# A change to a kernel

A Trainium2 kernel in Tile. Each change is traced through the code before it is run; then its result is given, and at the end why.

## The reference

~~~python
import math
import jax, jax.numpy as jnp
from jax import lax
import numpy as np
D_MODEL = 2048
BATCH = 1
SEQ = 256
DEPTH = 1
N_HEADS = 16
QK_NOPE_DIM = 128
ROPE_DIM = 64
V_HEAD_DIM = 128
Q_LORA_RANK = 512
KV_LORA_RANK = 512
MLA_WIDTH = N_HEADS * V_HEAD_DIM
CONV_WIDTH = D_MODEL
CONV_K = 3
ROPE_THETA = 10000.0
RMS_EPS = 1e-6
BLOCK_Q = 128
IN_SPLIT = [
    Q_LORA_RANK,
    KV_LORA_RANK,
    ROPE_DIM,
    MLA_WIDTH,
    CONV_WIDTH,
    CONV_WIDTH,
    CONV_WIDTH,
    CONV_WIDTH,
    D_MODEL,
    D_MODEL,
]
IN_TOTAL = sum(IN_SPLIT)
kernel_name = "hybrid_mla_shortconv_gated_merge"
def _rmsnorm(x, g):
    xf = x.astype(jnp.float32)
    r = lax.rsqrt(jnp.mean(xf * xf, axis=-1, keepdims=True) + RMS_EPS)
    return (xf * r * g.astype(jnp.float32)).astype(x.dtype)
def _rope_tables(positions):
    inv_freq = ROPE_THETA ** (-jnp.arange(0, ROPE_DIM, 2, dtype=jnp.float32) / ROPE_DIM)
    ang = positions.astype(jnp.float32)[..., None] * inv_freq
    return jnp.cos(ang), jnp.sin(ang)
def _apply_rope(x, cos, sin):
    xf = x.astype(jnp.float32)
    x1, x2 = jnp.split(xf, 2, axis=-1)
    out = jnp.concatenate([x1 * cos - x2 * sin, x1 * sin + x2 * cos], axis=-1)
    return out.astype(x.dtype)
def _causal_mla_attention(q_nope, q_rope, k_nope, k_rope, v):
    b, s, h, _ = q_nope.shape
    nb = s // BLOCK_Q
    scale = 1.0 / math.sqrt(QK_NOPE_DIM + ROPE_DIM)
    qn_blocks = q_nope.reshape(b, nb, BLOCK_Q, h, QK_NOPE_DIM).transpose(1, 0, 2, 3, 4)
    qr_blocks = q_rope.reshape(b, nb, BLOCK_Q, h, ROPE_DIM).transpose(1, 0, 2, 3, 4)
    key_pos = jnp.arange(s, dtype=jnp.int32)
    def one_block(args):
        qn, qr, blk = args
        sc = (jnp.einsum('bqhd,bkhd->bhqk', qn, k_nope)
              + jnp.einsum('bqhr,bkr->bhqk', qr, k_rope)).astype(jnp.float32) * scale
        q_pos = blk * BLOCK_Q + jnp.arange(BLOCK_Q, dtype=jnp.int32)
        mask = key_pos[None, :] <= q_pos[:, None]
        sc = jnp.where(mask[None, None], sc, -jnp.inf)
        p = jax.nn.softmax(sc, axis=-1).astype(v.dtype)
        return jnp.einsum('bhqk,bkhd->bqhd', p, v)
    out = lax.map(one_block, (qn_blocks, qr_blocks, jnp.arange(nb, dtype=jnp.int32)))
    return out.transpose(1, 0, 2, 3, 4).reshape(b, s, h, V_HEAD_DIM)
def setup_inputs(seed: int = 0) -> dict:
    key = jax.random.key(seed)
    ks = jax.random.split(key, 16)
    f32 = jnp.float32
    def w(k, shape, fan_in):
        return jax.random.normal(k, shape, f32) * (fan_in ** -0.5)
    def gain(k, n):
        return 1.0 + 0.02 * jax.random.normal(k, (n,), f32)
    x = jax.random.normal(ks[0], (BATCH, SEQ, D_MODEL), f32)
    start = jax.random.randint(ks[1], (BATCH, 1), 0, 1024, dtype=jnp.int32)
    positions = start + jnp.arange(SEQ, dtype=jnp.int32)[None, :]
    return {
        "x": x,
        "positions": positions,
        "pre_norm_g": gain(ks[2], D_MODEL),
        "w_in": w(ks[3], (D_MODEL, IN_TOTAL), D_MODEL),
        "q_a_norm_g": gain(ks[4], Q_LORA_RANK),
        "w_q_b": w(ks[5], (Q_LORA_RANK, N_HEADS * (QK_NOPE_DIM + ROPE_DIM)), Q_LORA_RANK),
        "kv_a_norm_g": gain(ks[6], KV_LORA_RANK),
        "w_kv_b": w(ks[7], (KV_LORA_RANK, N_HEADS * (QK_NOPE_DIM + V_HEAD_DIM)), KV_LORA_RANK),
        "conv_w": w(ks[8], (CONV_K, CONV_WIDTH), CONV_K),
        "w_o_mla": w(ks[9], (MLA_WIDTH, D_MODEL), MLA_WIDTH),
        "w_o_conv": w(ks[10], (CONV_WIDTH, D_MODEL), CONV_WIDTH),
        "w_out": w(ks[11], (D_MODEL, D_MODEL), D_MODEL),
        "post_norm_g": gain(ks[12], D_MODEL),
    }
def reference(x, positions, pre_norm_g, w_in, q_a_norm_g, w_q_b, kv_a_norm_g, w_kv_b,
              conv_w, w_o_mla, w_o_conv, w_out, post_norm_g):
    b, s, _ = x.shape
    cos, sin = _rope_tables(positions)
    for _layer in range(DEPTH):
        h = _rmsnorm(x, pre_norm_g)
        proj = jnp.einsum('bsd,de->bse', h, w_in)
        cuts = [int(c) for c in np.cumsum(IN_SPLIT)[:-1]]
        (q_a, c_kv, k_rope, z_mla, c_in, b_gate, c_gate, z_conv,
         g_mla, g_conv) = jnp.split(proj, cuts, axis=-1)
        q = jnp.einsum('bsr,re->bse', _rmsnorm(q_a, q_a_norm_g), w_q_b)
        q = q.reshape(b, s, N_HEADS, QK_NOPE_DIM + ROPE_DIM)
        q_nope, q_rope = q[..., :QK_NOPE_DIM], q[..., QK_NOPE_DIM:]
        kv = jnp.einsum('bsr,re->bse', _rmsnorm(c_kv, kv_a_norm_g), w_kv_b)
        kv = kv.reshape(b, s, N_HEADS, QK_NOPE_DIM + V_HEAD_DIM)
        k_nope, v = kv[..., :QK_NOPE_DIM], kv[..., QK_NOPE_DIM:]
        q_rope = _apply_rope(q_rope, cos[:, :, None, :], sin[:, :, None, :])
        k_rope = _apply_rope(k_rope, cos, sin)
        attn = _causal_mla_attention(q_nope, q_rope, k_nope, k_rope, v)
        attn = attn.reshape(b, s, MLA_WIDTH) * jax.nn.silu(z_mla)
        y_mla = jnp.einsum('bse,ed->bsd', attn, w_o_mla)
        u = c_gate * c_in
        u_pad = jnp.pad(u, ((0, 0), (CONV_K - 1, 0), (0, 0)))
        conv = sum(conv_w[k] * u_pad[:, k:k + s] for k in range(CONV_K))
        y_conv = jnp.einsum('bse,ed->bsd', b_gate * conv * jax.nn.silu(z_conv), w_o_conv)
        merged = jax.nn.sigmoid(g_mla) * y_mla + jax.nn.sigmoid(g_conv) * y_conv
        out = jnp.einsum('bsd,de->bse', merged, w_out)
        x = x + _rmsnorm(out, post_norm_g)
    return x
_drawn_inputs = setup_inputs
def setup_inputs(seed=0):
    import zlib
    import numpy as np
    out = dict(_drawn_inputs(seed))
    spreads = {}
    factors = {'q_a_norm_g': 8.0, 'kv_a_norm_g': 8.0, 'post_norm_g': 4.103}
    for name, (base, spread) in spreads.items():
        noise = np.random.default_rng([zlib.crc32(name.encode()), seed]).standard_normal(out[name].shape)
        drawn = base * np.exp(spread * noise) if base else spread * noise
        out[name] = __import__('jax').numpy.asarray(drawn.astype(out[name].dtype))
    for name, factor in factors.items():
        out[name] = (out[name] * factor).astype(out[name].dtype)
    return out
~~~

## The kernel

This version passes the check below. Parts that the changes do not touch are left out, as marked.

~~~python
import math
from contextlib import ExitStack
import numpy as np
import concourse.bass as bass
import concourse.tile as tile
from concourse import mybir
from concourse._compat import with_exitstack
from concourse.masks import make_causal_mask, make_identity
F32 = mybir.dt.float32
F32R = mybir.dt.float32r
I32 = mybir.dt.int32
AF = mybir.ActivationFunctionType
ALU = mybir.AluOpType
PSUM = bass.MemoryType.PSUM
P = 128
S = 256
NT = S // P
D = 2048
KD = D // P
H = 16
# ... lines 21 to 23 left out
R = 512
KR = R // P
HG = 2
NG = H // HG
HV = 4
NV = H // HV
# ... lines 30 to 32 left out
UNIT = 2048
# ... lines 34 to 37 left out
PV = {}
_at = 0
for _name, _n in (
    ("pre_g", KD), ("q_g", KR), ("kv_g", KR),
# ... lines 42 to 49 left out
def _parts_exact(bits, n):
# ... lines 51 to 53 left out
    for _ in range(n):
# ... lines 55 to 63 left out
TERMS = [(w, c) for m, w, c in sorted(_terms, reverse=True) if m > 2.0**-29]
@with_exitstack
def tile_layer(ctx: ExitStack, tc: tile.TileContext, xw, w0, xb, x, pos, pvec, post_g, wc, wz, wcv, wkr, wqk, wqr, wv, cwr, wsq, xf, out):
# ... lines 67 to 79 left out
    dram = ctx.enter_context(tc.tile_pool(name="dram", bufs=1, space=bass.MemoryType.DRAM))
    plan = []
    def add(ap, width=UNIT):
        plan.append((ap, width))
        return len(plan) - 1
    u_qa = [add(xw[i - 3] if i > 2 else None, 2 * XW) for i in range(KD // 2)]
    u_ckv = [add(wc[k]) for k in range(4)]
    u_kr = add(wkr, HALF)
    u_gate, u_head, u_grp = [[0] * 4 for _ in range(NV)], [[0] * 4 for _ in range(H)], {}
    made = {h: [] for h in range(H)}
    for h in range(H):
# ... lines 91 to 95 left out
    for h in range(H):
# ... lines 97 to 101 left out
    for i, j in order:
        if i == "z":
            u_gate[j // 4][j % 4] = add(wz[j // 4, j % 4])
        elif i in ("a", "r", "v"):
            u_grp[i, j] = add({"a": wqk, "r": wqr, "v": wv}[i][j], R if i == "r" else UNIT)
        else:
            u_head[i][j] = add(wcv[i, j])
    u_first = [add(wsq[0, 0, k]) for k in range(2)]
    u_d = [[[None] * 4 for n in range(4)] for c in range(4)]
    for n, c in [(n, c) for n in (2, 3) for c in range(4)]:
        for k in range(4):
            u_d[c][n][k] = add(wsq[n, c, k])
    out_order = [(0, 0), (0, 1), (1, 0), (1, 1), (0, 2), (1, 2), (0, 3), (1, 3)]
    out_order += [(c, k) for c in (2, 3) for k in range(4)]
    u_out = {ck: add(wsq[4, ck[0], ck[1]]) for ck in out_order}
    raws, splits, early = {}, {}, {}
    done = {"raw": 0, "split": 0, "end": u_first[1] + 1}
    def load_raw(i):
        ap, w = plan[i]
        t = early.get(i)
        if t is None:
            t = wpool.tile([P, UNIT], F32, name=f"raw{i}", tag="raw", bufs=3)
        if i == 0:
# ... lines 125 to 130 stand in the diff
            d = nc.sync.dma_start(out=t[:, a:b], in_=piece)
            if i >= u_first[0]:
                tc.keep_in_program_order(d)
        raws[i] = t
        if i == u_qa[5]:
            tc.keep_in_program_order(nc.sync.dma_start(out=tables_pi, in_=pos))
        if i == u_ckv[1]:
            tc.keep_in_program_order(nc.sync.dma_start(out=x_tok, in_=x))
    def split_unit(i):
        t, w = raws.pop(i), plan[i][1]
        parts = []
        if i == u_kr:
            t = t[:, :w].rearrange("p (k c) -> p k c", k=KD)
            for h in range(2):
                both = wpool.tile([P, HALF], F32R, name=f"whi{i}_{h}", tag="whi", bufs=5)
                both = both[:, :].rearrange("p (k j c) -> p k j c", k=KD // 2, j=2)
                ks = slice(h * KD // 2, (h + 1) * KD // 2)
                split_act(both[:, :, 0], both[:, :, 1], t[:, ks])
# ... lines 149 to 151 left out
        if i <= u_qa[-1]:
            hi, lo = (wpool.tile([P, HALF], F32R, name=f"{o}{i}", tag=o, bufs=5) for o in ("whi", "wlo"))
            for j in range(2):
                k, o = 2 * i + j, j * XW
                src = x_first if k == 0 else t[:, o : o + S]
                split_scaled(x_both, src, k)
# ... lines 158 to 160 left out
        for h in range(0, w, HALF):
            n = min(HALF, w - h)
            if u_out[3, 0] <= i < u_out[3, 3]:
                both = spool.tile([P, 2, HALF], F32R, name=f"whl{i}_{h}", tag=LAST[len(last_parts)], bufs=1)
                last_parts.append(both)
                hi, lo = both[:, 0, :], both[:, 1, :]
            else:
                hi = wpool.tile([P, HALF], F32R, name=f"whi{i}_{h}", tag="whi", bufs=5)
                lo = wpool.tile([P, HALF], F32R, name=f"wlo{i}_{h}", tag="wlo", bufs=5)
# ... lines 170 to 172 left out
    def ahead(i, raw=3, split=1):
# ... lines 174 to 176 left out
        while done["split"] < min(i + 1 + split, done["end"]):
            while done["raw"] <= done["split"]:
                load_raw(done["raw"])
                done["raw"] += 1
            split_unit(done["split"])
            done["split"] += 1
    def take(i):
        ahead(i)
        return pieces(splits.pop(i))
    def pieces(parts):
# ... lines 187 to 193 left out
    def product(ps, a, b, first, last, **kw):
        (ah, al), (bh, bl) = a, b
        matmul(ps, ah, bh, start=first, stop=False, **kw)
        matmul(ps, ah, bl, start=False, stop=False, **kw)
        matmul(ps, al, bh, start=False, stop=last, **kw)
    def products(items, **kw):
        for ps, (ah, al), (bh, _), first, _ in items:
            matmul(ps, ah, bh, start=first, stop=False, **kw)
            matmul(ps, al, bh, start=False, stop=False, **kw)
        for ps, (ah, _), (_, bl), _, last in items:
            matmul(ps, ah, bl, start=False, stop=last, **kw)
    def first_parts(blocks):
        for ps, w, both, first, _ in blocks:
            matmul(ps[:, :], w[0], both, start=first, stop=False)
    def second_parts(blocks):
        for ps, w, both, _, last in blocks:
            matmul(ps[:, :S], w[1], both[:, :S], start=False, stop=last)
    def split_act(hi, lo, src, keep=False, later=False):
        a = nc.scalar.activation(hi, src, AF.Copy)
        b = nc.vector.tensor_tensor(lo, src, hi.bitcast(F32), op=ALU.subtract)
        if keep:
            tc.keep_in_program_order(a)
        if keep or later:
# ... lines 217 to 220 left out
    def col(name, k=0):
        o, _ = PV[name]
# ... lines 223 to 232 left out
    for _ in range(8):
# ... lines 234 to 245 left out
    class Both:
        def __init__(self, n):
            self.tiles = [both_tile(n, i) for i in range(4)]
        def __getitem__(self, key):
            p, k, s = key
            return self.tiles[k // 4][p, k % 4, s]
    x_both = Both("x")
    fstack = ctx.enter_context(ExitStack())
    fp = fstack.enter_context(tc.tile_pool(name="fp", bufs=1, side="right"))
    at_f = fp.tile([P, H, S], F32, name="at_f")
    cv_f = fp.tile([P, KD, S], F32, name="cv_f")
# ... lines 257 to 273 left out
    for i, area in enumerate((cv_f[:, :n, :], cv_f[:, n : 2 * n, :], at_f[:, H - n :, :])):
        early[u_qa[3 + i]] = area.rearrange("p k s -> p (k s)")
    def temp(name, shape=(P, S), dt=F32, bufs=2, tag=None):
        tag, n = tag or name.rstrip("0123456789_"), shape[-1]
# ... lines 278 to 280 left out
    def turned(src, via, n, far=None, queue=nc.gpsimd):
        via = via[:, : P * n]
        v = via.rearrange("p (q k x) -> p q k x", q=4, k=n)
        nc.vector.transpose(v.rearrange("p q k x -> p k q x"), src)
        if far is None:
            far = dram.tile([P, P * n], F32, name="far", tag=f"far{n}", bufs=4)[:, :]
        def go():
            f = far.rearrange("(q y) (i m) -> i y q m", q=4, i=4)
            for i in range(4):
                m = via[32 * i : 32 * i + 32, :].rearrange("y (q m) -> y q m", q=4)
                tc.keep_in_program_order(queue.dma_start(out=f[i], in_=m))
        def come(dst):
            tc.keep_in_program_order(queue.dma_start(out=dst, in_=far))
        return go, come
# ... lines 295 to 320 left out
    def input_norm():
# ... lines 322 to 329 left out
        far = dram.tile([NT, S // NT], F32, name="far_r")
        rows_of = rt[:, :].rearrange("(q y) x -> y q x", q=4)
        for t in range(NT):
            tc.keep_in_program_order(
                nc.gpsimd.dma_start(out=far[t, :].rearrange("(q x) -> q x", q=4), in_=rows_of[t])
            )
        return lambda: tc.keep_in_program_order(
            nc.gpsimd.dma_start(out=r_x[:, :], in_=far[:, :].rearrange("t s -> (t s)").unsqueeze(0).to_broadcast([P, S]))
# ... lines 338 to 395 left out
    def rope(src, dst, keep=False):
        a, b = temp("rp_a", bufs=1), temp("rp_b", bufs=1)
        first = nc.vector.tensor_tensor(a[:, :], src, cos_t[:, :], op=ALU.mult)
        if keep:
# ... lines 400 to 404 left out
    def latent_products(pss, k, w, wk):
        cols = [x_both[:, k, o : o + P] for o in (0, P, S, S + P)]
        wh, wl_ = w(wk, R)
        for i, ws, first, last in ((0, wh, True, False), (2, wh, False, False), (0, wl_, False, True)):
            for t in range(NT):
                matmul(
                    pss[t][:, :], cols[i + t], ws, start=first and k == 0, stop=last and k == KD - 1
                )
    def latent_norm(name, pss, then=None):
        f = lat_f[name]
        ss = squares(name, [(pss[t][:, :], f[:, t, :]) for t in range(NT)])
# ... lines 416 to 422 left out
        far = dram.tile([P, NT * R], F32, name=f"far_{name}")
        for t in range(NT):
            nc.scalar.activation(f[:, t, :], pss[t][:, :], AF.Copy, scale=r[:, t : t + 1])
            go, _ = turned(f[:, t, :], temp("cw", (P, 512), bufs=2), 4, far[:, t * R : (t + 1) * R], nc.sync)
            go()
        return lambda: tc.keep_in_program_order(
            nc.sync.dma_start(out=f, in_=far[:, :].rearrange("p (t c) -> p t c", t=NT))
# ... lines 430 to 440 left out
    for i in range(KD // 2):
        ahead(u_qa[i], raw=3 + len(early), split=0)
        if i == 0:
            next(table_parts)
# ... lines 445 to 448 left out
    for i in range(4):
        w = take(u_ckv[i])
        for k4 in range(4):
            latent_products(ps_c, 4 * i + k4, w, k4)
# ... lines 453 to 455 left out
        if i == 3:
            next(table_parts)
            qa_come()
    ahead(u_kr)
    w = splits.pop(u_kr)
    ps = bank("kr")
    for k in range(KD):
        matmul(ps[:, :], w[k // 8][:, k % 8], x_both[:, k, :], start=k == 0, stop=k == KD - 1)
    ckv_come = latent_norm("ckv", ps_c)
    tc.keep_in_program_order(nc.scalar.activation(warm[:, :], mhalf[:, :], AF.Sigmoid))
    next(table_parts)
# ... lines 467 to 474 left out
    def pair(name, shape, bufs=1):
        return [temp(f"{name}_{n}", shape, F32R, bufs, tag=f"{name}_{n}") for n in ("hi", "lo")]
    groups = {}
    def narrow(names, w, j, src, **kw):
        pss = [bank(n, **kw) for n in names]
        blocks = [
            (ps, w((j + i) * KR + k, P), src[:, k, :], k == 0, k == KR - 1)
            for i, ps in enumerate(pss) for k in range(KR)
        ]
        first_parts(blocks)
        def rest():
            second_parts(blocks)
            for ps in pss:
# ... lines 488 to 491 left out
    def group_a(g, together=False):
        w = take(u_grp["a", g])
        q = narrow([f"qn{g}_{j}" for j in range(HG)], w, 0, qa)
        keys = lambda: narrow([f"kn{g}_{j}" for j in range(HG)], w, HG, ckv)
# ... lines 496 to 518 left out
    def group_v(v):
        vv = pair("vv", (P, NT, HV * DV))
        w = take(u_grp["v", v])
        for t in range(NT):
            ps = bank(f"vv{v}_{t}", **({"tag": "cv", "bufs": 2} if v else {}))
            for k in range(KR):
                c = [ckv[:, k, o + t * P : o + (t + 1) * P] for o in (0, S)]
                product(ps[:, :], c, w(k, HV * DV), k == 0, k == KR - 1)
# ... lines 527 to 531 left out
    def finish_all(*steps):
        for g in steps:
            for _ in g:
# ... lines 535 to 550 left out
    def softmax(h, sc, wide_sc, behind):
# ... lines 552 to 579 left out
        go, come = turned(p[:, :], temp("via", (P, 3 * P), bufs=1), 3)
        go()
# ... lines 582 to 587 left out
    def values(h, pt):
# ... lines 589 to 592 left out
        both = o[:, :].rearrange("p (i q) -> p i q", i=2)
        mm = matmul
        mm(both, vv[0][:, 0, vs], pt[:, :, :S], start=True, stop=False)
        yield
        mm(o[:, :S], vv[1][:, 0, vs], pt[:, 0, :S], start=False, stop=False)
        mm(o[:, P:S], vv[1][:, 1, vs], pt[:, 0, S:], start=False, stop=False)
        mm(both[:, :, P:], vv[0][:, 1, vs], pt[:, :, S:], start=False, stop=True)
        at = at_t[:, h // HV, :, :].rearrange("p t (i k x) -> p t i k x", i=4, k=HV)[:, :, :, j, :]
        f = temp("f")
        whole(f[:, :], o)
        nc.vector.tensor_tensor(at, f[:, :].rearrange("p (t i x) -> p t i x", t=NT, i=4), at, op=ALU.mult)
        if j == HV - 1:
            g = h // HV
            tc.keep_in_program_order(
                nc.gpsimd.dma_start(out=far_at[g][:, :], in_=at_f[:, 4 * g : 4 * g + 4, :].rearrange("p k s -> p (k s)"))
            )
    at_t = at_f[:, :, :].rearrange("p (v t k) s -> p v t (k s)", v=NV, t=NT)
    far_at, far_cv, far_m = (
        [dram.tile([P, NT * 512], F32, name=f"far_{n}{g}") for g in range(4)] for n in ("at", "cv", "m")
# ... lines 612 to 621 stand in the diff
        quarter(z_ps["now"], take(u_gate[v][i]), i)
    def gates_done(v):
        for t in range(NT):
            ps, g, r = z_ps["now"][t], at_t[:, v, t, :], r_col[:, t : t + 1]
            nc.scalar.activation(g, ps[:, :], AF.Sigmoid, scale=r)
            now = nc.vector.scalar_tensor_tensor(g, ps[:, :], r, g, op0=ALU.mult, op1=ALU.mult)
            if v == 0:
                tc.keep_in_program_order(now)
    def gates_turn(v, t):
        g = at_t[:, v, t, :]
        go, come = turned(g, temp("cw", (P, 512), bufs=2), 4)
        go()
        return lambda: come(g)
    cv_t = cv_f[:, :, :].rearrange("p (j t k) s -> p j t (k s)", j=4, t=NT)
    cv_ps = {}
    def channels(h, i):
# ... lines 638 to 648 stand in the diff
            ps, r = cv_ps["now"][t], r_col[:, t : t + 1]
            w, u = cv_w[:, t, :], cv_t[:, j, t, :]
            if n == 0:
                nc.scalar.activation(u, ps[:, :], AF.Copy, scale=r)
            elif n == 1:
                nc.vector.scalar_tensor_tensor(u, ps[:, :], r, u, op0=ALU.mult, op1=ALU.mult)
            elif n == 2:
                nc.scalar.activation(w, ps[:, :], AF.Copy, scale=r)
            else:
                g = temp("cg", (P, 512), bufs=1)
                nc.scalar.activation(g[:, :], ps[:, :], AF.Sigmoid, scale=r)
                nc.vector.scalar_tensor_tensor(g[:, :], ps[:, :], r, g[:, :], op0=ALU.mult, op1=ALU.mult)
                nc.vector.tensor_tensor(w, w, g[:, :], op=ALU.mult)
    def channels_join(j, t):
        u, w = cv_t[:, j, t, :], cv_w[:, t, :]
        nc.vector.tensor_tensor(u, u, w, op=ALU.mult)
        via = temp("cw", (P, 512), bufs=2) if t else temp("mv2", (P, 512), bufs=1, tag="mv2x")
        go, _ = turned(u, via, 4, far_cv[j][:, 512 * t : 512 * (t + 1)])
        go()
        return lambda: None
    def taps(j, t):
# ... lines 670 to 680 left out
        def tap(d):
# ... lines 682 to 686 left out
        cws = [tap(d) for d in (1, 2)]
# ... lines 688 to 691 left out
        cw = tap(0)
# ... lines 693 to 697 left out
    KH = KD // 2
    FORMS = ("11", "5", "6", "7", "22", "3", "12")
    far_form = {n: dram.tile([P, KH * 2 * P], F32, name=f"far_form{n}") for n in FORMS}
    def make_forms():
        kq = KH // 2
        for c in range(2):
# ... lines 704 to 713 left out
                    nc.vector.scalar_tensor_tensor(
                        x, x, col("pre_g", KH * i + kq * c + k), r_x[:, :], op0=ALU.mult, op1=ALU.mult
                    )
                yield
            a11, a21 = area[:, 0, :, :P], area[:, 0, :, P:]
            a12, a22 = area[:, 1, :, :P], area[:, 1, :, P:]
            u, w, f7, f3 = (
                cv_f[:, 8 + 2 * i : 10 + 2 * i, :].rearrange("p a (b s) -> p (a b) s", b=2) for i in range(4)
            )
            def tt(o, a, b, op):
                nc.vector.tensor_tensor(o, a, b, op=op)
            def part(n, src, sign=1.0):
                f = early_pool.tile([P, kq, 2, P], F32R, name=f"form{n}_{c}", tag="form", bufs=2)
                hi, lo = f[:, :, 0, :], f[:, :, 1, :]
                nc.scalar.activation(hi, src, AF.Copy, scale=sign)
                if sign == 1.0:
                    nc.vector.tensor_tensor(lo, src, hi.bitcast(F32), op=ALU.subtract)
                else:
# ... lines 732 to 738 stand in the diff
            todo = (
                ("11", a11, 1.0, None), ("22", a22, 1.0, None), ("12", a12, 1.0, (u, a22, a21, ALU.subtract)),
                ("5", u, 1.0, (w, u, a11, ALU.add)), ("6", w, -1.0, (f7, a11, a21, ALU.subtract)),
                ("7", f7, 1.0, (f3, w, a12, ALU.subtract)), ("3", f3, 1.0, None),
            )
            for n, src, sign, following in todo:
                go = part(n, src, sign)
                if following:
                    tt(*following)
                yield
                go()
        while True:
            yield
    form, sums = {}, {}
    def bring_form(n):
        tc.keep_in_program_order(
            nc.sync.dma_start(
                out=form[n][:, :, :, :].rearrange("p k j c -> p (k j c)").bitcast(F32), in_=far_form[n][:, :]
            )
        )
    form_steps = make_forms()
    tap, coming, ps_by_head = None, [], {}
    def arrive():
        coming.pop(0)()
    def score(h, later=False):
        made_here = scores(h)
        def rest():
            ps_by_head[h], come = made_here(later)
            coming.append(come)
        return rest if later else rest()
    def turned_unit(far, both, first, tag=None, queue=nc.sync):
        box = []
        def load():
            name = f"turned_{both.name}{first}"
            if tag:
                t = spool.tile([P, UNIT], F32, name=name, tag=tag, bufs=1)
            else:
                t = wpool.tile([P, UNIT], F32, name=name, tag="raw", bufs=3)
# ... lines 777 to 788 stand in the diff
    class Late(list):
        def __init__(self, name, make):
            list.__init__(self, [None] * 4)
            self.name, self.make = name, make
        def __getitem__(self, i):
            if list.__getitem__(self, i) is None:
# ... lines 795 to 802 stand in the diff
            estack.close()
            lstack.close()
            fleft = main.enter_context(tc.tile_pool(name="fleft", bufs=1, reuse_waits="tile"))
            form["11"] = fleft.tile([P, KH, 2, P], F32R, name="form_11", tag="f11", bufs=1)
            for u in range(2):
                early[u_first[u]] = sums["rt", u] = fleft.tile([P, UNIT], F32, name=f"first_rt{u}", tag=f"rt{u}", bufs=1)
        if at == 0:
            for i in range(4):
                gates(v, i)
                if v == 0 and i == 0:
                    ckv_come()
                elif v == 0 and i == 1:
                    key_rope()
                elif v == 0 and i == 2:
                    latent_split("qa", qa, "q_g")
                elif v and i == 0:
# ... lines 819 to 834 stand in the diff
                arrive()
        if h == 0:
            ahead(u_grp["r", 0])
            for i in first:
                finish_all(make(*i))
# ... lines 840 to 845 stand in the diff
            arrive()
        if at == 0:
            coming.append(gates_turn(v, 0))
        channels(h, 1)
        if at == 0:
            arrive()
            coming.append(gates_turn(v, 1))
        else:
            pt = turn(ps_by_head.pop(h - 1))
        if h == H - 2:
            score(h + 1)
        if at == 2 or h == H - 1:
            next(tap)
        if at == 2:
            arrive()
        if 0 < h < 8:
            next(form_steps)
        channels(h, 2)
# ... lines 864 to 870 stand in the diff
            steps.append(values(h - 1, pt))
        for g in steps:
            next(g)
        if not at:
            arrive()
            if v:
                coming.append(channels_join(v - 1, 0))
        ahead_by_one = at in (0, 2) and h < H - 2
        if ahead_by_one:
            rest = score(h + 1, later=True)
        finish_all(*steps[::-1])
        if h == H - 1:
            pt = turn(ps_by_head.pop(h))
        channels(h, 3)
        if ahead_by_one:
            rest()
        if at == 2 or h == H - 1:
            next(tap)
        while len(coming) > ahead_by_one and h < H - 1:
            arrive()
        if h == H - 1:
            finish_all(values(h, pt))
        if at == 3:
            coming.append(channels_join(v, 1))
        if at == 1:
            tap = taps(v, 1)
            next(tap)
        elif at == 3 and h + 1 < H or h == H - 2:
            tap = taps(v, 0)
            next(tap)
# ... lines 901 to 909 left out
    last_parts = []
    def form_tile(pool, n):
        return pool.tile([P, KH, 2, P], F32R, name=f"form_{n}", tag=f"f{n}", bufs=1)
    def sum_tile(name, tag, u):
        pool = fleft if tag == "rt" else spool
        return pool.tile([P, UNIT], F32, name=name, tag=f"{tag}{u}", bufs=1)
    def first_sums(tag):
        for u in range(2):
            sums[tag, u] = sum_tile(f"first_{tag}{u}", tag, u)
    form["5"] = form_tile(spool, "5")
    first_sums("rb")
    for n in ("3", "12"):
        form[n] = form_tile(spool, n)
    first_sums("rc")
    for n in ("6", "7", "22"):
        form[n] = form_tile(spool, n)
    def wide(name, tag, bufs=1):
        return wides.tile([P, 512], F32, name=name, tag=tag, bufs=bufs)
# ... lines 928 to 935 stand in the diff
    def later(n, fn):
        pending.setdefault(now[0] + n, []).append(fn)
    def unit(load=None, split=None, mm=None, after=None):
        seq.append([load, split, mm, after])
    def plain(i, pss, both, kk, after=None):
        def load():
            if done["raw"] <= i:
                load_raw(i)
                done["raw"] += 1
        def split():
            if done["split"] <= i:
                split_unit(i)
                done["split"] += 1
            return pieces(splits.pop(i))
        def mm(w):
            if kk == 0:
                pss.extend(bank(f"sq{i}_{t}") for t in range(NT))
            products([
                (
                    pss[t][:, :], [both(k)[:, o + t * P : o + (t + 1) * P] for o in (0, S)], w(k - 4 * kk, 512),
                    k == 0, k == KD - 1,
# ... lines 957 to 959 left out
        unit(load, split, mm, after)
    def block(c, n, both, afters, last):
        pss = []
        out = []
        for kk in range(4):
            plain(u_d[c][n][kk], pss, both, kk, (lambda: last(pss)) if kk == 3 else afters.get(kk))
            out.append(seq.pop())
        return out
    met = {}
    def meet(c, t, combine):
        met[c, t] = met.get((c, t), 0) + 1
        if met[c, t] == 2:
            combine(c, t)
    def branch_block(c, both, n, combine):
        sums_of[n, c] = []
        def last(pss):
            for t in range(NT):
                sums_of[n, c].append(pss[t])
                meet((n, c), t, combine)
        return block(c, n, lambda k: both[k // 4][:, k % 4, :], {}, last)
    def weigh(nc_, t):
# ... lines 981 to 987 stand in the diff
            c, t = wanted.pop(0)
            fetched[c, t] = wide(f"m{c}_{t}", "y", 2)
# ... lines 990 to 1001 stand in the diff
        def load(b, k, tag):
            def go():
                t = sums.pop((tag, k % 2)) if (tag, k % 2) in sums else sum_tile(f"b{i}_{b}_{k}", tag, k % 2)
                tc.keep_in_program_order(nc.sync.dma_start(out=t[:, :], in_=wsq[n, c + b, k]))
                raw[b, k] = t
            return go
        def add_by_transfer(dst, b, k):
            tc.keep_in_program_order(nc.gpsimd.dma_start(out=dst[:, :], in_=wsq[n, c + b, k], accum_op=ALU.add))
        def split(name, u, src, plus, then):
            def go():
                if i == 0 and name == "Q1":
                    raw[src] = sums.pop(("rt", u))
                    return pieces(splits.pop(u_first[u]))
                t = raw[src]
                if plus:
                    nc.vector.tensor_tensor(t[:, :], t[:, :], raw[plus][:, :], op=ALU.add)
                out = []
                for h in range(2):
                    hi = wpool.tile([P, HALF], F32R, name=f"shi{i}_{name}{u}_{h}", tag="whi", bufs=5)
                    lo = wpool.tile([P, HALF], F32R, name=f"slo{i}_{name}{u}_{h}", tag="wlo", bufs=5)
                    split_act(hi[:, :], lo[:, :], t[:, h * HALF : (h + 1) * HALF])
                    out.append((hi, lo))
                if then:
                    add_by_transfer(raw[then[0], u], then[1], 2 + u)
                return pieces(out)
            return go
        def mm(b, f, u, first, last):
            tag, bufs = {"X": ("st", 1), "Z": ("cv", 2), "Y": ("o", 1)}[b]
            def go(w):
                if first and u == 0:
                    banks[b] = bank(f"s{b}{i}", tag=tag, bufs=bufs)
                products(
                    [
                        (
                            banks[b][:, :], (form[f][:, k, 0, :], form[f][:, k, 1, :]), w(k - 4 * u, 512),
                            first and k == 0, k == KH - 1,
                        )
                        for k in range(4 * u, 4 * u + 4)
                    ],
                    **({} if first else {"skip_group_check": True}),
                )
            return go
# ... lines 1044 to 1053 left out
        def done_c():
            copy("c", "X")
            later(1, lambda: plus("c", "Z"))
            later(2, lambda: gate("c", 1, 1, -1.0))
# ... lines 1058 to 1060 left out
        def done_z():
            plus("b", "Z")
            later(1, lambda: gate("b", 1, 0, -1.0))
        def done_y():
            plus("a", "Y")
            later(1, lambda: gate("a", 0, 0, 1.0))
        items = [
            ("Q1", (0, 0), None, None, "11", "X", True, False, lambda: copy("a", "X")),
            ("V5", (0, 0), (1, 0), (1, 1), "5", "Z", True, False, None),
            ("V6", (0, 0), (1, 2), (0, 0), "6", "X", False, False, lambda: copy("b", "X")),
            ("V7", (1, 0), None, None, "7", "X", False, False, done_c),
            ("V3", (1, 2), None, None, "3", "Z", False, True, done_z),
            ("V4", (0, 0), None, None, "22", "X", False, True, done_x),
            ("Q2", (0, 2), None, None, "12", "Y", True, True, done_y),
        ]
        out = {}
        for name, (nb, k), p, then, f, b, first, last, after in items:
            out[name] = [
                [
                    None,
                    split(name, u, (nb, k + u), p and (p[0], p[1] + u), then and ((1 if name == "V5" else 0), then[0] if name == "V6" else 1)),
                    mm(b, f, u, first, last), after if u else None,
                ]
                for u in range(2)
            ]
        out["load"] = load
        return out
    ORDER = ("Q1", "V5", "V6", "V7", "V3", "V4", "Q2")
    def interleave(s, after):
        for name in ORDER:
            seq.extend(s[name])
            seq.extend(after.get(name, []))
    make_identity(nc, ident[:, :])
    p = [branch_block(c, at_b, 2, weigh) for c in range(4)]
    v = [branch_block(c, cv_b, 3, merge) for c in range(4)]
    s0, s1, s2, s3 = (paired(i, *a) for i, a in enumerate(((0, 0, weigh), (0, 2, weigh), (1, 0, merge), (1, 2, merge))))
    M_TAGS = ("f7", "f3", "f22", "f12")
# ... lines 1098 to 1109 stand in the diff
    def also(u, fn):
# ... lines 1111 to 1118 stand in the diff
        fetch()
    also(s2["V6"][1], lambda: first_fetches([(0, 1), (0, 0), (1, 0), (1, 1)]))
    also(s3["V6"][1], lambda: first_fetches([(2, 1), (2, 0), (3, 0), (3, 1)]))
    done["end"] = len(plan)
    pos = {id(u): i for i, u in enumerate(seq)}
    at_split = lambda u: max(0, pos[id(u)] - 2)
    raw_units = [u for u in seq if u[0]]
    loads = []
    for i, u in enumerate(raw_units):
        loads.append((at_split(u), at_split(raw_units[i - 3]) + 1 if i > 2 else -1 if i < 2 else 0, u[0]))
    for i in range(len(raw_units), len(raw_units) + 3):
        loads.append((len(seq) + i, at_split(raw_units[i - 3]) + 1, lambda: (load_raw(done["raw"]), done.update(raw=done["raw"] + 1))))
    sets = (s0, s1, s2, s3)
    AHEAD = 8
    for i, q in enumerate(sets):
        for name, b, k, tag, freed in (
            ("Q1", 0, 0, "rt", "V4"), ("V5", 1, 0, "rb", "Q2"), ("V6", 1, 2, "rc", "V3"), ("Q2", 0, 2, "rb", "V7"),
        ):
            for u in range(2):
                if i == 0 and name == "Q1":
                    continue
                need = at_split(q[name][u])
                by = q if name == "Q2" else sets[i - 1] if i else None
                free = at_split(by[freed][u]) + 1 if by else -1
                loads.append((need, max(free, need - AHEAD), q["load"](b, k + u, tag)))
    for name, n in (("V5", "5"), ("V6", "6"), ("V7", "7"), ("V3", "3"), ("V4", "22"), ("Q2", "12")):
        need = pos[id(s0[name][0])]
        loads.append((need - 1, need - AHEAD, lambda n=n: bring_form(n)))
    loads.sort(key=lambda l: (max(l[1], -1), l[0]))
    ns = 0
    ready = {}
    for j in range(-1, len(seq)):
        while loads and loads[0][1] <= j:
            loads.pop(0)[2]()
        if j < 0:
            continue
        while ns < min(j + 3, len(seq)):
            ready[ns] = seq[ns][1]()
            ns += 1
        now[0] = j
        while j + 3 - (done["split"] - u_out[0, 0]) > len(seq) and done["split"] < u_out[0, 0] + 2:
            split_unit(done["split"])
            done["split"] += 1
        w = ready.pop(j)
        if seq[j][2]:
            seq[j][2](w)
        for fn in pending.pop(j, []):
# ... lines 1166 to 1176 stand in the diff
                pss[t][:, :], [m_b[kk][:, k4, o + t * P : o + (t + 1) * P] for o in (0, S)], w(k4, 512),
                kk == 0 and k4 == 0, kk == 3 and k4 == 3,
            )
            for t in ts for k4 in range(4)
        ])
    pss = [[bank(f"out{c}_{t}") for t in range(NT)] for c in range(2)]
    for i, (c, kk) in enumerate(out_order[:4]):
        w = take(u_out[c, kk])
# ... lines 1185 to 1191 stand in the diff
    xr = op.tile([P, NT, D], F32, name="xr")
    og = op.tile([P, NT, D], F32, name="og")
    gb = op.tile([P, D], F32, name="gb")
    nc.scalar.dma_start(out=gb[:, :], in_=post_g.to_broadcast([P, D]))
    def out_block(c, t, ps):
        cs = slice(512 * c, 512 * c + 512)
        junk = op.tile([P, 512], F32, name=f"junk{c}_{t}", tag="junk", bufs=2)
        nc.scalar.activation(junk[:, :], ps[:, :], AF.Square, accum_out=ssq[:, t, c : c + 1])
        if c == 3 and t:
            return ps
        og_now = nc.vector.tensor_tensor(og[:, t, cs], ps[:, :], gb[:, cs], op=ALU.mult)
        if c == 3:
            tc.keep_in_program_order(og_now)
    last = []
    def row_norm(t):
        ss, rr = row_s[t], row_r[t]
        nc.scalar.activation(ss[:, :], ssq[:, t, 3:4], AF.Sqrt, scale=1.0 / D, bias=part[:, t : t + 1])
        tc.keep_in_program_order(nc.vector.reciprocal(rr[:, :], ss[:, :]))
# ... lines 1210 to 1217 left out
        tc.keep_in_program_order(nc.sync.dma_start(out=out[t * P : (t + 1) * P, a:b], in_=src))
# ... lines 1219 to 1243 left out
    for i, (c, kk) in enumerate(out_order[4:6]):
        w = take(u_out[c, kk])
        if i == 0:
            last_m[1]()
        out_products(pss[c], w, kk)
    nc.scalar.dma_start(out=xr[:, :, :], in_=x)
    for c in range(3):
        if c == 2:
            pss.append([bank(f"out{c}_{t}") for t in range(NT)])
        for kk in range(4) if c == 2 else (3,):
            out_products(pss[c], take(u_out[c, kk]), kk)
        for t in range(NT):
            out_block(c, t, pss[c][t])
    nc.vector.reduce_sum(part[:, :], ssq[:, :, :3], axis=mybir.AxisListType.X)
    nc.vector.tensor_scalar(part[:, :], part[:, :], 1.0 / D, EPS, op0=ALU.mult, op1=ALU.add)
    pss = [bank(f"out3_{t}") for t in range(NT)]
    for t in range(NT):
        for kk in range(4):
            if t == 0:
                last.append(take(u_out[3, kk]))
            out_products(pss, last[kk], kk, (t,))
        ps = out_block(3, t, pss[t])
# ... lines 1266 to 1273 left out
def kernel(x, positions, pre_norm_g, w_in, q_a_norm_g, w_q_b, kv_a_norm_g, w_kv_b,
# ... lines 1275 to 1286 left out
    wq = w_q_b.reshape(R, H, DN + DR)
    wkv = w_kv_b.reshape(R, H, DN + DV)
# ... lines 1289 to 1302 left out
    xt = x2.T.reshape(KD, P, S)
    xw = np.concatenate([xt, q_a.reshape(KD, P, R)], axis=2)
    arrays = {
# ... lines 1306 to 1317 left out
        ], axis=1).reshape(H, 4, P, UNIT),
        "wkr": np.ascontiguousarray(k_r.reshape(KD, P, DR).transpose(1, 0, 2)).reshape(P, KD * DR),
# ... lines 1320 to 1327 left out
        "xf": xt.reshape(2, KD // 2, P, S).transpose(0, 2, 1, 3).reshape(2, P, UNIT),
# ... lines 1329 to 1341 left out
~~~

## The check

Each version is built for the chip and then run in the instruction-level simulator with its race detector on. The run must end, and the outputs must be finite and agree with the reference within bounds. A version can fail by a data race, a semaphore race, a deadlock, NaN or inf, wrong values, a read of memory that it has not written, or a refusal by the build. The simulator fills memory that was never written with NaN and refuses most reads of bytes that still belong to an earlier tile. Tile gives a tile its slot at its first write; tiles of one tag take their slots in the order in which the code first writes them, while other ready work may be reordered; a deadlock over slots is found when the kernel is built.

## Change 1, to the kernel above

~~~diff
--- before.py
+++ after.py
@@ -125,6 +125,8 @@
             pieces = [(S, XW, w0), (XW, 2 * XW, xb[0])]
         elif i in (1, 2):
             pieces = [(j * XW, (j + 1) * XW, xb[2 * i - 1 + j]) for j in range(2)]
+        elif i in u_first:
+            pieces = []
         else:
             pieces = [(0, w, ap)]
         for a, b, piece in pieces:
@@ -612,10 +614,11 @@
     )
     z_ps = {}
     def quarter(pss, w, i):
-        products([
-            (pss[t][:, :], [x_both[:, k, o + t * P : o + (t + 1) * P] for o in (0, S)], w(k - 4 * i, 512), k == 0, k == KD - 1)
-            for t in range(NT) for k in range(4 * i, 4 * i + 4)
-        ])
+        for t in range(NT):
+            for k4 in range(4):
+                k = 4 * i + k4
+                a = [x_both[:, k, o + t * P : o + (t + 1) * P] for o in (0, S)]
+                product(pss[t][:, :], a, w(k4, 512), k == 0, k == KD - 1)
     def gates(v, i):
         if i == 0:
             z_ps["now"] = [bank(f"z{v}_{t}") for t in range(NT)]
@@ -638,11 +641,12 @@
         if i == 0:
             cv_ps["now"] = [bank(f"cv{h}_{t}", tag="cv", bufs=2) for t in range(NT)]
         quarter(cv_ps["now"], take(u_head[h][i]), i)
+        if h == H - 2 and i in (0, 2):
+            u = u_first[i // 2]
+            tc.keep_in_program_order(nc.sync.dma_start(out=early[u][:, :], in_=plan[u][0]))
         if i == 3:
             if h == H - 1:
-                at_u[0][0]()
                 ahead(u_first[0])
-                at_u[0][1]()
             channels_done(*divmod(h, 4))
     def channels_done(j, n):
         for t in range(NT):
@@ -732,7 +736,7 @@
                     nc.vector.scalar_tensor_tensor(lo, src, sign, hi.bitcast(F32), op0=ALU.mult, op1=ALU.subtract)
                 w = kq * 2 * P
                 return lambda: tc.keep_in_program_order(
-                    nc.gpsimd.dma_start(
+                    nc.sync.dma_start(
                         out=far_form[n][:, c * w : (c + 1) * w], in_=f[:, :, :, :].rearrange("p k j c -> p (k j c)").bitcast(F32)
                     )
                 )
@@ -777,12 +781,13 @@
             for i, f in enumerate(far):
                 tc.keep_in_program_order(queue.dma_start(out=t[:, i * 1024 : (i + 1) * 1024], in_=f[:, :]))
             box.append(t)
-        def split():
-            for i in range(len(far)):
+        def split(i):
+            def go():
                 for t in range(NT):
                     o = i * 1024 + t * 512
                     split_turned(box[0][:, o : o + 512], both[first + i], t)
-        return [load, split, None, None]
+            return go
+        return [[load if i == 0 else None, split(i), None, None] for i in range(len(far))]
     def split_turned(src, both, t):
         ts, lo = slice(t * P, (t + 1) * P), slice(t * P + S, (t + 1) * P + S)
         split_act(quarters(both[:, :, ts]), quarters(both[:, :, lo]), by_rows(src, 4))
@@ -795,8 +800,8 @@
                 self[i] = self.make(i)
             return list.__getitem__(self, i)
     at_b, cv_b = (Late(n, lambda i, n=n: both_tile(n, i)) for n in ("at", "cv"))
-    at_u = [turned_unit(far_at[a:b], at_b, a) for a, b in ((0, 2), (2, 3), (3, 4))]
-    cv_u = [turned_unit(far_cv[a:b], cv_b, a) for a, b in ((0, 2), (2, 4))]
+    at_u = [u for a, b in ((0, 2), (2, 3), (3, 4)) for u in turned_unit(far_at[a:b], at_b, a)]
+    cv_u = [u for a, b in ((0, 2), (2, 4)) for u in turned_unit(far_cv[a:b], cv_b, a)]
     for h in range(H):
         v, at = divmod(h, HV)
         if h == H - 2:
@@ -819,16 +824,15 @@
                     arrive()
                 elif v and i == 1:
                     pt = turn(ps_by_head.pop(h - 1))
-                    next(tap)
                 elif v and i == 2:
                     o = values(h - 1, pt)
                     next(o)
                     finish_all(make("v", v))
                     score(h)
                     finish_all(o)
-            if v:
-                next(tap)
-            else:
+                elif v and i == 3:
+                    next(tap)
+            if not v:
                 latent_split("ckv", ckv, "kv_g")
             gates_done(v)
             if v:
@@ -840,6 +844,8 @@
         if at == 2:
             score(h)
         channels(h, 0)
+        if v and at == 0:
+            next(tap)
         if h == 0:
             score(h)
         if at in (1, 3) and h < H - 1:
@@ -864,7 +870,7 @@
         if h < 8:
             next(form_steps)
             next(form_steps)
-        if h == H - 2:
+        if h == H - 1:
             bring_form("11")
         steps = [make(*i, *([at == 3] if i[0] == "a" else [])) for i in made[h]]
         if at:
@@ -928,8 +934,7 @@
     kept = {}
     def keep(key, t):
         kept[key] = dram.tile([P, 512], F32, name="kept_" + "_".join(map(str, key)))
-        queue = nc.gpsimd if key[0] == "m" else nc.scalar
-        tc.keep_in_program_order(queue.dma_start(out=kept[key][:, :], in_=t[:, :]))
+        tc.keep_in_program_order(nc.sync.dma_start(out=kept[key][:, :], in_=t[:, :]))
     def again(key, t):
         tc.keep_in_program_order(nc.gpsimd.dma_start(out=t[:, :], in_=kept[key][:, :]))
     seq, pending, now = [], {}, [0]
@@ -981,7 +986,7 @@
         n, c = nc_
         g = gate_of[n, c, t]
         nc.vector.tensor_tensor(g[:, :], sums_of[n, c][t][:, :], g[:, :], op=ALU.mult)
-        keep(("m", c, t), g)
+        later(1, lambda: keep(("m", c, t), g))
     fetched, wanted = {}, []
     def fetch():
         if wanted:
@@ -990,12 +995,14 @@
             again(("m", c, t), fetched[c, t])
     def merge(nc_, t):
         n, c = nc_
+        if (c, t) not in fetched:
+            fetch()
         g, m = gate_of[n, c, t], fetched.pop((c, t))
         nc.vector.tensor_tensor(g[:, :], sums_of[n, c][t][:, :], g[:, :], op=ALU.mult)
         nc.vector.tensor_tensor(m[:, :], m[:, :], g[:, :], op=ALU.add)
-        go, _ = turned(m[:, :], g[:, :], 4, far_m[c][:, 512 * t : 512 * (t + 1)])
-        go()
-        fetch()
+        go, _ = turned(m[:, :], g[:, :], 4, far_m[c][:, 512 * t : 512 * (t + 1)], nc.sync)
+        later(1, go)
+        later(1, fetch)
     sums_of, gate_of = {}, {}
     def paired(i, n, c, combine):
         banks, raw, res = {}, {}, {}
@@ -1098,12 +1105,12 @@
     m_b = Late("m", lambda i: spool.tile([P, 4, 2 * S], F32R, name=f"m_both{i}", tag=M_TAGS[i], bufs=1))
     m_load = [turned_unit(far_m[a:b], m_b, a, tag, nc.gpsimd) for a, b, tag in ((0, 2, "rc0"), (2, 3, "rc1"), (3, 4, "rb1"))]
     interleave(s0, {
-        "Q1": p[0][:2], "V5": at_u[1:2] + p[0][2:3] + at_u[2:3] + p[0][3:],
+        "Q1": at_u[:1] + p[0][:1] + at_u[1:2] + p[0][1:2], "V5": at_u[2:3] + p[0][2:3] + at_u[3:] + p[0][3:],
         "V6": p[1][:1], "V7": p[1][1:2], "V3": p[1][2:3], "V4": p[1][3:],
     })
     interleave(s1, {"Q1": p[2][:2], "V5": p[2][2:], "V7": p[3][:1], "V3": p[3][1:2], "V4": p[3][2:3], "Q2": p[3][3:]})
     interleave(s2, {
-        "Q1": cv_u[:1] + v[0][:2], "V5": cv_u[1:] + v[0][2:], "V7": v[1][:1], "V3": v[1][1:2], "V4": v[1][2:3], "Q2": v[1][3:],
+        "Q1": cv_u[:1] + v[0][:1] + cv_u[1:2] + v[0][1:2], "V5": cv_u[2:3] + v[0][2:3] + cv_u[3:] + v[0][3:], "V7": v[1][:1], "V3": v[1][1:2], "V4": v[1][2:3], "Q2": v[1][3:],
     })
     interleave(s3, {"Q1": v[2][:2], "V5": v[2][2:], "V7": v[3][:1], "V3": v[3][1:2]})
     seq.extend(v[3][2:])
@@ -1111,8 +1118,9 @@
         old = u[3]
         u[3] = lambda: (old and old(), fn())
     for u, m in ((s3["V7"][1], 0), (v[3][2], 1)):
-        also(u, m_load[m][0])
-    also(s3["V4"][1], m_load[0][1])
+        also(u, m_load[m][0][0])
+    also(s3["V4"][0], m_load[0][0][1])
+    also(s3["V4"][1], m_load[0][1][1])
     def first_fetches(order):
         wanted.extend(order)
         fetch()
@@ -1166,11 +1174,14 @@
             fn()
         if seq[j][3]:
             seq[j][3]()
+    for n in sorted(pending):
+        for fn in pending.pop(n):
+            fn()
     for l in loads:
         l[2]()
     assert not pending
     assert not wanted and not fetched
-    last_m = m_load[2]
+    last_m = m_load[2][0]
     def out_products(pss, w, kk, ts=range(NT)):
         products([
             (
@@ -1185,7 +1196,7 @@
         if i == 0:
             last_m[0]()
         elif i == 2:
-            m_load[1][1]()
+            m_load[1][0][1]()
         out_products(pss[c], w, kk)
     main.close()
     op = ctx.enter_context(tc.tile_pool(name="op", bufs=1))
~~~

### Trace

1. Hunks, in the diff's order.
 - `load_raw`: units in `u_first` get `pieces = []`.
 - `quarter`: `product` per (t, k) replaces one `products` list, on the z and cv banks.
 - `channels`: at h = 14 and i = 0, 2 the sync queue loads `early[u]` (tags rt0, rt1). At h = 15 the calls to `at_u[0]` go.
 - Form stores move from gpsimd to sync.
 - `turned_unit` returns a list of units, with one split per quarter of the data (tag "raw", bufs 3). `at_u` and `cv_u` are flattened.
 - `next(tap)` moves from i = 1 and loop end to i = 3 and after `channels(h, 0)`. `bring_form("11")` moves to h = 15.
 - `keep` always uses sync. `weigh` defers its `keep` by one step.
 - `merge` may fetch on demand and defers both `go` (writes `far_m`) and `fetch` by one step.
 - The interleaves, the `also` calls, the drain of `pending`, `last_m` and the `m_load` indices are adjusted.

2. `u_first`. Is each tile written before `split_unit` reads it? At h = 14 the loop head sets `early[u_first[u]]` for u = 0, 1. Then `dma_start(out=early[u][:, :], in_=plan[u][0])` fills [128, 2048] at i = 0 and i = 2. The splits come no earlier than h = 15, where both DMAs are already in the program. Tile makes the split wait for them. The source `wsq[0, 0, k]` is what the removed path loaded. Closed by that DMA line.

3. `quarter`. For i = 0, t = 0, k4 = 0, `product` issues ah·bh with start=True, then ah·bl, then al·bh. For i = 3, k4 = 3 the last matmul has stop=True. Each t has its own bank, so t = 1's start clears no bits of t = 0's bank. The PSUM page of the Trainium skill confines `first_mm` clearing to the bank and quadrants written. The three terms are the same, only reordered.

4. Form stores and `bring_form("11")`. The store to `far_form` and the load from it both sit on sync. The skill's DMA page says one queue does not order a read behind a write, but Tile tracks the DRAM tile and adds the semaphore. `form["11"]` exists from h = 14 and its first reader is Q1, after the loop. Nothing is read early here.

5. Taps. For v ≥ 1 the generator made at at == 3 is advanced once there, once at i = 3, and once after `channels(h, 0)`: three advances, as before. The third precedes `gates_turn(v, 0)` and `channels_join(v - 1, 0)`, so the u block is complete when the join reads it. The body of `taps` is mostly left out, and no verdict rests on it.

6. Raw slots. Sequence s0 starts Q1u0(0), Q1u1(1), at0(2), p00(3), at1(4), p01(5), V5u0(6), V5u1(7), at2(8). The raw units are at0, p00, p01, at2. The load of at2 is released at `at_split(at0) + 1` = 1. The second split of at0's tile, in at1, is traced at j = 2. So the fourth raw tile's first write is traced before the first tile's last read. Is that a cycle? The DMA waits for the slot. The at1 split needs only at0's load, traced at j = -1, and a slot for `at_b[1]`. It reads nothing from a later sync DMA. The DMA can wait on sync while ScalarE and VectorE finish the split. s2 repeats this: v10's load is traced at b + 7 and cv3's split at b + 8, where cv3 reads only the tile cv2 loaded. No cycle appears in the printed lines.

7. The deferred `merge`. `far_m[c]` is now written by `later(1, go)`, where `later` files under `now[0] + 1`. The readers are `m_load[0]` after s3's V7u1, `m_load[1]` after `v[3][2]`, and `last_m` after the loop. With L = len(seq), the tail of seq is Q2u0 (L-4), Q2u1 (L-3), v[3][2] (L-2), v[3][3] (L-1), since `seq.extend(v[3][2:])` follows s3's Q2.

8. Columns 0 and 1, read by `m_load[0]`. Their merges end shortly after s2's Q2 and the v[1][3] behind it. s3's V7u1 comes about ten units later, so one step of delay does no harm.

9. Column 2, read by `m_load[1]` (`far_m[2:3]`). s3 is `paired(3, 1, 2, merge)`. Its item Q2 has `done_y` as the after of Q2u1, so `done_y` runs at j = L-3. It calls `plus("a", "Y")` and `later(1, lambda: gate("a", 0, 0, 1.0))`, so the gate runs from `pending` at j = L-2. Its arguments 0, 0 name column 2 + 0, t = 0. That fits the fetch order (2,1), (2,0), (3,0), (3,1). The body of `gate` is left out, but `merge` uses `gate_of[n, c, t]`, so it cannot precede the gate.

10. At j = L-2, then:
 - The pending functions run gate a and `merge((3, 2), 0)`. The merge computes m and calls `later(1, go)`, filed under L-1.
 - `seq[j][3]()` of v[3][2] runs next, holding `m_load[1][0][0]` through `also(u, m_load[m][0][0])`. It traces a gpsimd DMA of all 1024 columns of `far_m[2]` into tag rc1.
 - At j = L-1, `go` traces the write of `far_m[2][:, 0:512]`.
 Before the change `go()` stood inside `merge`, ahead of that load. Does anything restore the order? Tile takes dependencies from program order, so it sees a read followed by a write and makes the write wait for the read. The queues, gpsimd and sync, do not help. Columns 512 to 1023 (t = 1) come from the gate in `done_x` at V4 and are in place. Columns 0 to 511 have no writer before the read, because `far_m2` is a DRAM tile of its own.

11. The rest. `m_load[2]` loads after `pending` is drained, so column 3's `go` at step L precedes it. At L-1 the pending fetch brings (3,0), and the second merge fetches (3,1) on demand, so `fetched` ends empty. `m_load[1][0][1]` later splits the unwritten half into `m_b[2]`, which feeds the output matmuls.

12. Forecast. The raw-slot order of step 6 is only a risk and has no visible cycle. The early read of `far_m[2]` is certain on every schedule, since program order fixes it. The DMA reads 512 columns that nothing has written, and NaN would follow from them. The expected first failure is the read of unwritten memory, with NaN in the values as its other face.

Verdict before the run: it reads memory that it has not written, or goes out of bounds (chance of passing: 6 in 100).

### Result

The version produced NaN or inf.

~~~text
NonfiniteError: far_m2_650 has 65536 nan elements, 50%
~~~

## Trying a fix

Step 10 found this fault: of far_m2's 128 x 1024 elements, the 65536 NaN ones, 50%, are columns 0 to 511, whose `go` is traced at L-1 behind the load at L-2. The load must follow that `go`; moving it to `v[3][3]` keeps the deferral.

~~~diff
--- before.py
+++ after.py
@@ -1118,5 +1118,5 @@
         old = u[3]
         u[3] = lambda: (old and old(), fn())
-    for u, m in ((s3["V7"][1], 0), (v[3][2], 1)):
+    for u, m in ((s3["V7"][1], 0), (v[3][3], 1)):
         also(u, m_load[m][0][0])
     also(s3["V4"][0], m_load[0][0][1])
~~~

At L-1 the pending functions run before `seq[j][3]()`, so the deferred write of far_m2 now precedes its load and Tile makes the load wait. Tag rc1 gets the tile of the `far_m[2]` load one step later, still before `m_load[1][0][1]` and `last_m`. The gpsimd load now waits for a sync store traced ahead of it, and no cycle shows. A fault hidden behind the NaN, or a slot cycle in left-out lines, remains possible. Chance of passing: 82 in 100.

The patched version passed the check.

The run confirms that tracing the load at L-1, behind the pending `go`, removes the NaN and that no slot cycle or second fault follows in the check; the patched version was not run on a chip. The patch cures the fault. It gives up one step of lead for the `far_m[2]` load and keeps the deferral of `go`. That `go` for t = 0 falls on L-1 still rests on the left-out body of `gate`. The other hunks were not tested alone.

## Why change 1 failed

The rule comes from the code: `pending.pop(j, [])` runs before `seq[j][3]()`, and Tile orders accesses as traced, so a read traced first gets no wait for a later write. Before the change `go()` stood inside `merge`, which protected the load. A chip would be harmed too: the load would take whatever bytes the DRAM held, then feed them to the output products.

The trace in hindsight. The mechanism was found, in steps 9 and 10. Two statements are false. Step 12: "The expected first failure is the read of unwritten memory"; the report is NaN in `far_m2`, which the step called only the "other face". Step 11: "At L-1 the pending fetch brings (3,0), and the second merge fetches (3,1) on demand". `first_fetches` calls `fetch()` twice, which brings (2,1) and (2,0). The fetch that follows the merge of (2,1) brings (3,0), and the one that follows the merge of (2,0) brings (3,1) at L-1, before the merges of column 3, so neither of them fetches on demand. `fetched` still ends empty, and the fault does not depend on this. Steps 9 and 10 rested on the left-out bodies of `gate` and `done_x`. The patched version keeps the raw-slot order of step 6 and the tap moves of step 5, so the doubt about a cycle there is settled for the build and the simulator.

To carry over. When a store to a DRAM tile is deferred by a step of a software schedule, check for each load of that tile that it is still traced after every deferred store whose data it must read, counting which of pending functions and after-hooks run first within a step.
